# A change to a kernel

A Trainium2 kernel in raw Bass. Each change is traced through the code before it is run; then its result is given, and at the end why.

## The inputs

From the reference program:

~~~python
D_MODEL = 1024
BATCH = 1
SEQ = 512
DEPTH = 1
D_MIX = D_MODEL
HEAD_DIM = 64
ATTN_HEADS = (D_MIX // 2) // HEAD_DIM
ATTN_DIM = ATTN_HEADS * HEAD_DIM
CONV_DIM = D_MIX - ATTN_DIM
CONV_K = 3
IDX_HEADS = 8
IDX_DIM = 64
IDX_SCALE = (IDX_DIM ** -0.5) * (IDX_HEADS ** -0.5)
TOPK_KEYS_MAX = 256
QUERY_BLOCK = 128
ROPE_THETA = 500000.0
ROPE_DIM = HEAD_DIM // 4
N_EXPERTS = 64
TOP_K_EXPERTS = 8
EXPERT_DIM = 256
SHARED_DIM = 256
ROUTED_SCALE = 2.5
DISPATCH_BLOCK = 128
EPS = 1e-6
IN_SPLITS = (CONV_DIM, CONV_DIM, CONV_DIM, ATTN_DIM, ATTN_DIM, ATTN_DIM,
             IDX_HEADS * IDX_DIM, IDX_DIM, IDX_HEADS)
IN_COLS = sum(IN_SPLITS)
DEPTH_2 = 2
CHUNK = 64
Q_BLOCK = 128
N_MIXERS = 2
N_A = (DEPTH_2 + 1) // 2
N_B = DEPTH_2 // 2
MLA_HEADS = 8
MLA_NOPE = 128
MLA_ROPE = 64
MLA_V = 128
MLA_Q_RANK = 384
MLA_KV_RANK = 256
MLA_IN = MLA_Q_RANK + MLA_KV_RANK + MLA_ROPE
ROPE_THETA_2 = 10000.0
DIFF_HEADS = 8
DIFF_HEAD_DIM = 64
DIFF_V = 2 * DIFF_HEAD_DIM
def setup_inputs(seed=0):
    out = dict(first_inputs(seed))
    for name, value in second_inputs(seed + 1).items():
        if name != "x":
            out[name + "_2"] = value
    return out
def setup_inputs(seed=0):
    import zlib
    import numpy as np
    out = dict(_drawn_inputs(seed))
    spreads = {}
    factors = {'q_norm_g': 8.0,
     'k_norm_g': 8.0,
     'kidx_norm_g': 5.12,
     'mla_g_q_2': 8.0,
     'mla_g_kv_2': 8.0,
     'diff_lam_k1_2': 2.908,
     'diff_lam_q2_2': 56.472,
     'diff_lam_k2_2': 200.0,
     'diff_g_sub_2': 70.75}
    for name, (base, spread) in spreads.items():
        noise = np.random.default_rng([zlib.crc32(name.encode()), seed]).standard_normal(out[name].shape)
        drawn = base * np.exp(spread * noise) if base else spread * noise
        out[name] = __import__('jax').numpy.asarray(drawn.astype(out[name].dtype))
    for name, factor in factors.items():
        out[name] = (out[name] * factor).astype(out[name].dtype)
    return out
~~~

## The kernel

This version passes the check below. Parts that the changes do not touch are left out, as marked.

~~~python
from contextlib import ExitStack
import numpy as np
import concourse.bass as bass
from concourse import mybir
ALU = mybir.AluOpType
ACT = mybir.ActivationFunctionType
AX_X = mybir.AxisListType.X
F32 = mybir.dt.float32
F32R = mybir.dt.float32r
I32 = mybir.dt.int32
P = 128
D = 1024
S = 512
DT = D // P
NB = S // P
HD = 64
# ... lines 17 to 47 left out
def tiles_of(ms, ks, per_chunk):
# ... lines 49 to 56 left out
    for a in range(0, len(flat), whole):
        out.append([(u, k, t, f, l) for t, (u, k, f, l) in enumerate(flat[a:a + whole])])
# ... lines 59 to 78 left out
def build(nc, wstream, wada, cvec, consts, cols, rbias, positions, wexp, wrouter, lists, xT, out, first=True, second=True):
    with ExitStack() as ctx:
        sems = {}
        def sem(name):
            if name not in sems:
                sems[name] = ctx.enter_context(nc.semaphore(name))
            return sems[name]
# ... lines 86 to 116 left out
        PS = ctx.enter_context(nc.psum_tensor("PS", [P, 8, 512], F32))
# ... lines 118 to 249 left out
        def linear(name, pattern, loops, units, rhs, evac_act, evac_dve, act_incs=None, before=(), extra_dve=None,
                   ready=None, chunk0=None, rhs_u=None, extra_pe=None, extra_act=None, k_ready=None, late_pe=None,
# ... lines 252 to 257 left out
            for x, u in enumerate(inner):
                finished[u0 + u] = (unit_done, inner_at[0] + x + 1, len(inner))
            for c, tiles in enumerate(pattern):
# ... lines 261 to 266 left out
            for c, tiles in enumerate(pattern):
# ... lines 268 to 285 left out
            def _(pe):
                if ready:
                    pe.wait_ge(*ready)
                def body(i):
                    for c, tiles in enumerate(pattern):
# ... lines 291 to 294 left out
                        for w, (u, k, t, f, l) in enumerate(tiles):
# ... lines 296 to 374 left out
            def _(dve):
# ... lines 376 to 378 left out
                def body(i):
                    for c in range(n):
# ... lines 381 to 384 left out
                        if extra_dve:
                            extra_dve(dve, c, i)
# ... lines 387 to 400 left out
        def layer_norm(per, eps, gain, bias, high=None, low=None, whole_before=None):
# ... lines 402 to 562 left out
            hooks = dict(extra_pe=pe_hook, late_pe=pe_late, extra_act=act_hook, extra_dve=dve_hook)
# ... lines 564 to 718 left out
        def token_major(name, chunks, xh, xl, dst, extra_dve=None, extra_act=None, extra_pe=None, free=None, banks=(2, 3, 4, 5), ready=()):
# ... lines 720 to 722 left out
            def _(pe):
                for w in ready:
                    pe.wait_ge(*w)
                for c in range(chunks):
                    ci = c0 + c
                    pe.wait_ge(split_done, ci + 1)
                    for kk in range(2):
                        k = 2 * c + kk
                        for tb in range(NB):
                            r = slice(tb * P, tb * P + P)
                            w = slice(kk * 512, kk * 512 + 512)
                            mm = three_pass(PS[:, banks[tb], :], xh(k)[:, r], xl(k)[:, r],
# ... lines 735 to 739 left out
            def _(act):
# ... lines 741 to 745 left out
                if free:
                    act.wait_ge(*free)
                for tb in range(NB):
                    nc.scalar.activation(dst(tb), PS[:, banks[tb], :], ACT.Copy).then_inc(evac, 1)
            @stage("dve")
            def _(dve):
                for c in range(chunks):
                    split_dve(dve, c0 + c + AHEAD)
                    if extra_dve:
                        extra_dve(dve, c)
# ... lines 756 to 821 left out
        if first:
# ... lines 823 to 959 left out
            QI = place("QI", [P, 4, S], 13312)
# ... lines 961 to 966 left out
            SC = place("SC", [P, 3, S], 17408)
            Ea = place("Ea", [P, 3, 1, S], 17408)
            ACC = place("ACCI", [P, 3, S], 18944)
            CVh = place("CVh", [P, 4, S], 20480, F32R)
            CVT = place("CVT", [P, S], 22528)
            WI = place("WI", [P, NB, 8], 23040)
            M8 = place("M8", [P, 8], 23072)
            RS = place("RS", [P, 2, NB, 2], 23080)
            RW = place("RW", [P, S], 22528)
            heads_in, in0 = tally("head_gain", 14)
            (summed, sm0), (rooted, ro0), (inverted, ve0) = (tally("head_" + x, 9) for x in ("sums", "root", "squares"))
            (turned, tu0), (roped, rp0) = tally("head_rotated", 13), tally("head_done", 13)
            def source(u):
                return KI[:] if u == 0 else WIT[:] if u == 1 else QI[:, u - 2, :] if u < 6 else K1[:, u - 6, :] if u < 10 \
                    else Q1[:, u - 10, :]
            def normed(u):
                return 0 if u == 0 else u - 5
            def roped_at(u):
                return 0 if u == 0 else u - 1
            def in1_evac(act, u, i, b, g):
                unit_wait(act, g, i, 14)
                if u == 0 or u >= 6:
                    n = normed(u)
                    if n >= 2:
                        act.wait_ge(summed, sm0 + n - 1)
                    nc.scalar.activation(sq[:, n % 2, :], PS[:, b, :], ACT.Square)
                    gain = col("ki_g") if u == 0 else col("k_g") if u < 10 else col("q_g")
                    nc.scalar.activation(source(u), PS[:, b, :], ACT.Identity, bias=const("zero"),
                                         scale=gain).then_inc(bank_free[b], 1)
                else:
                    nc.scalar.activation(source(u), PS[:, b, :], ACT.Copy).then_inc(bank_free[b], 1)
                act.drain().then_inc(heads_in, 1)
            def sums(pe, u):
                n = normed(u)
                pe.wait_ge(heads_in, in0 + u + 1)
                if n:
                    pe.wait_ge(rooted, ro0 + n)
                for tb in range(NB):
                    mm = nc.tensor.matmul(PS[:, 4, 8 * (n % 2) + 2 * tb:8 * (n % 2) + 2 * tb + 2],
                                          sq[:, n % 2, tb * P:(tb + 1) * P], const("headones")[:, 0:P:HD],
                                          start=True, stop=True)
                mm.then_inc(summed, 1)
            def spread(pe, u):
                n = normed(u)
                pe.wait_ge(sem("head_wide"), n + 1)
                for tb in range(NB):
                    nc.tensor.matmul(PS[:, 3, tb * P:(tb + 1) * P], RW[:, tb * P:(tb + 1) * P], const("ident"),
                                     start=True, stop=True)
            def rotate(pe, u):
                x = roped_at(u)
                pe.wait_ge(heads_in, in0 + u + 1)
                if x:
                    pe.wait_ge(roped, rp0 + x)
                if u == 0 or u >= 6:
                    spread(pe, u)
                nc.tensor.matmul(PS[:, 2, :], const("rot1"), source(u), start=True, stop=True).then_inc(turned, 1)
            def root(act, u):
                n = normed(u)
                act.wait_ge(summed, sm0 + n + 1)
                nc.scalar.activation(RS[:, n % 2, :, :].rearrange("p a b -> p (a b)"), PS[:, 4, 8 * (n % 2):8 * (n % 2) + 8],
                                     ACT.Sqrt, bias=const("eps6"), scale=1.0 / HD).then_inc(rooted, 1)
            def widen(act, u):
                n = normed(u)
                act.wait_ge(inverted, ve0 + n + 1)
                if n:
                    act.wait_ge(turned, tu0 + roped_at(u))
                nc.scalar.activation(RW[:].rearrange("p (a d) -> p a d", d=HD),
                                     RS[:, n % 2, :, :].rearrange("p a b -> p (a b)").unsqueeze(2).broadcast_to([P, 2 * NB, HD]),
                                     ACT.Copy).then_inc(sem("head_wide"), 1)
            def invert(dve, u):
                n = normed(u)
                dve.wait_ge(rooted, ro0 + n + 1)
                r = RS[:, n % 2, :, :].rearrange("p a b -> p (a b)")
                nc.vector.reciprocal(r, r).then_inc(inverted, 1)
            def rope(dve, u):
                x = roped_at(u)
                dve.wait_ge(turned, tu0 + x + 1)
                src = source(u)
                nc.vector.tensor_tensor(rstd[:], PS[:, 2, :], CS[:, 1, :], ALU.mult)
                nc.vector.tensor_tensor(src, src, CS[:, 0, :], ALU.mult)
                dve.drain()
                nc.vector.tensor_tensor(src, src, rstd[:], ALU.add)
                if u == 0 or u >= 6:
# ... lines 1050 to 1076 stand in the diff
                        op = nc.vector.tensor_scalar(ACC[:, j - 1, 0:w], SC[:, n % 3, 0:w], WI[:, j, h:h + 1], None,
                                                     ALU.mult)
                    else:
                        op = nc.vector.scalar_tensor_tensor(out=ACC[:, j - 1, 0:w], in0=SC[:, n % 3, 0:w],
# ... lines 1081 to 1087 stand in the diff
                w = P * (j + 1)
                acc = ACC[:, j - 1, 0:w]
                if r == 0:
                    dve.drain()
                    nc.vector.tensor_tensor(acc[:, w - P:w], acc[:, w - P:w], const("causal_fill"), ALU.add)
                    dve.drain()
                nc.vector.max(M8[:], acc)
                dve.drain()
                nc.vector.match_replace(acc, M8[:], acc, TAKEN)
                dve.drain()
                if r == 15:
                    nc.vector.tensor_scalar(SELM[:, j, 0:w], acc, -3.2e38, NEG, ALU.is_gt, ALU.mult)
                    dve.drain()
            def front_pe(pe, c):
                if c == 2:
                    sums(pe, 0)
                    pe.wait_ge(heads_in, in0 + 2)
                    for tb in range(NB):
                        mm = nc.tensor.transpose(PS[:, 3, tb * 8:tb * 8 + 8], WIT[0:8, tb * P:(tb + 1) * P],
                                                 const("ident")[0:8, 0:8])
                    mm.then_inc(sem("wi_t"), 1)
                if c == 4:
# ... lines 1110 to 1119 stand in the diff
                if 8 <= c <= 15:
                    root(act, c - 2)
                if c == 4:
# ... lines 1123 to 1130 stand in the diff
                if c == 3:
                    dve.wait_ge(sem("wi_t"), 1)
                    nc.vector.tensor_scalar(WI[:].rearrange("p a b -> p (a b)"), PS[:, 3, 0:32], IDX_SCALE, None, ALU.mult)
                    dve.wait_ge(sem("sin"), 1)
                    dve.drain()
                    invert(dve, 0)
                if c == 5:
# ... lines 1138 to 1145 stand in the diff
                    for n in range((c - 11) * 32 // 9, (c - 10) * 32 // 9):
                        top_round(dve, n)
                for n in range(16):
                    if ADA_HOOK[n] == c:
                        ada_late(dve, n)
            nothing = plain(None, 0)[0]
            linear("in1", tiles_of(14, 8, 8), 1, 14, ht, in1_evac, nothing, extra_pe=front_pe, extra_act=front_act,
                   extra_dve=lambda dve, c, i: front_dve(dve, c), k_ready=lambda pe, k: pe.wait_ge(norm_out, no0 + k + 1))
            conv_x, conv_u, conv_full, conv_high, conv_low = (sem("conv_" + x) for x in ("x", "u", "full", "high", "low"))
            def conv_load(act, t, b):
                if t:
                    act.wait_ge(conv_u, t)
                nc.scalar.activation(U[:], PS[:, b, :], ACT.Copy).then_inc(bank_free[b], 1)
                act.drain().then_inc(conv_x, 1)
            def conv_gate(dve, t, b):
                dve.wait_ge(conv_x, t + 1)
                nc.vector.tensor_tensor(U[:], PS[:, b, :], U[:], ALU.mult).then_inc(bank_free[b], 1)
                dve.drain()
            def conv_taps(dve, t):
                w = [col("conv_w", 4 * k + t) for k in range(3)]
                nc.vector.tensor_scalar(GT[:], U[:], w[2], None, ALU.mult)
                dve.drain()
                nc.vector.scalar_tensor_tensor(out=GT[:, 1:S], in0=U[:, 0:S - 1], scalar=w[1], in1=GT[:, 1:S],
                                               op0=ALU.mult, op1=ALU.add)
                dve.drain()
                nc.vector.scalar_tensor_tensor(out=GT[:, 2:S], in0=U[:, 0:S - 2], scalar=w[0], in1=GT[:, 2:S],
                                               op0=ALU.mult, op1=ALU.add)
                dve.drain().then_inc(conv_u, 1)
            def conv_out(dve, t, b):
                if t:
                    dve.wait_ge(conv_high, t)
                nc.vector.tensor_tensor(CVT[:], PS[:, b, :], GT[:], ALU.mult).then_inc(bank_free[b], 1)
                dve.drain().then_inc(conv_full, 1)
            def cv0_act(act, u, i, b, g):
                if u == 0:
                    unit_wait(act, g, i, 2)
                    conv_load(act, 0, b)
            def cv0_dve(dve, u, i, b, g):
                if u == 1:
                    unit_wait(dve, g, i, 2)
                    conv_gate(dve, 0, b)
                    conv_taps(dve, 0)
            linear("cv0", tiles_of(2, 8, 8), 1, 2, ht, cv0_act, cv0_dve, extra_pe=lambda pe, c: front_pe(pe, 14 + c),
                   extra_act=lambda act, c: front_act(act, 14 + c), extra_dve=lambda dve, c, i: front_dve(dve, 14 + c))
            v1_in = token_major("v1", 4, Hh, Hl, lambda tb: V1[:, tb, :], extra_pe=lambda pe, c: front_pe(pe, 16 + c),
                                extra_act=lambda act, c: front_act(act, 16 + c),
                                extra_dve=lambda dve, c: front_dve(dve, 16 + c), free=(roped, rp0 + 13), banks=(4, 5, 6, 7))
            cv1 = CHUNK_AT["cv1"]
            cu0 = unit_at[0]
            unit_at[0] += 10
            def cv_bank(f):
                return (cu0 + f) % 2
            def fill_pe(pe, s):
                f, part = s // 3, s % 3
                if f >= 10:
                    return
                ci = cv1 + f
                if part == 0:
                    pe.wait_ge(split_done, ci + 1)
                    pe.wait_ge(bank_free[cv_bank(f)], (cu0 + f) // 2 + 1)
                for k in (range(0, 3), range(3, 6), range(6, 8))[part]:
                    r = slice(k * P, k * P + P)
                    mm = three_pass(PS[:, cv_bank(f), :], wh[:, ci % RING, r], wl[:, ci % RING, r], *ht(k), k == 0, k == 7)
                if part == 2:
                    mm.then_inc(chunk_used, 1)
            def fill_act(act, s):
                f, part = s // 3, s % 3
                if part == 0 and f < 10:
                    split_act(act, cv1 + f + AHEAD)
                if part == 0 and 1 <= f <= 10 and (f - 1) % 3 == 1:
                    act.wait_ge(chunk_used, cv1 + f + RING)
                    conv_load(act, (f + 1) // 3, cv_bank(f - 1))
                if part == 1 and 1 <= f <= 10 and (f - 1) % 3 == 0:
                    t = (f - 1) // 3
                    act.wait_ge(conv_full, t + 1)
                    nc.scalar.activation(CVh[:, t, :], CVT[:], ACT.Copy).then_inc(conv_high, 1)
            def fill_dve(dve, s):
                f, part = s // 3, s % 3
                if s < 16:
                    top_round(dve, 32 + s)
                if s in ADA_LATE:
                    ada_late(dve, ADA_LATE[s])
                if part == 0 and f < 10:
                    split_dve(dve, cv1 + f + AHEAD)
                if part == 0 and 1 <= f <= 10 and (f - 1) % 3 == 2:
                    dve.wait_ge(chunk_used, cv1 + f + RING)
                    conv_gate(dve, f // 3, cv_bank(f - 1))
                if part == 1 and 1 <= f <= 10 and (f - 1) % 3 == 2:
                    conv_taps(dve, f // 3)
                if part == 0 and 1 <= f <= 10 and (f - 1) % 3 == 0:
                    dve.wait_ge(chunk_used, cv1 + f + RING)
                    conv_out(dve, (f - 1) // 3, cv_bank(f - 1))
                if part == 2 and 1 <= f <= 10 and (f - 1) % 3 == 0:
                    t = (f - 1) // 3
                    dve.wait_ge(conv_high, t + 1)
                    nc.vector.tensor_tensor(CVl[:, t, :], CVT[:], CVh[:, t, :].bitcast(F32),
                                            ALU.subtract).then_inc(conv_low, 1)
            def a1_ready(pe):
                pe.wait_ge(*v1_in)
                pe.wait_ge(roped, rp0 + 13)
            heads_out = attention("a1", 8, 1, HD,
                      lambda h, m: [(Q1[(h % 2) * HD:(h % 2) * HD + HD, h // 2, :],
                                     K1[(h % 2) * HD:(h % 2) * HD + HD, h // 2, :])],
                      lambda h, kb: V1[:, kb, h * HD:(h + 1) * HD],
                      lambda h, j: Oh[(h % 2) * HD:(h % 2) * HD + HD, h // 2, j * P:(j + 1) * P],
                      lambda h, j: Ol[(h % 2) * HD:(h % 2) * HD + HD, h // 2, j * P:(j + 1) * P],
                      lambda dve, h, j, w, m: SELM[:, j, 0:w] if j else const("causal"), HD ** -0.5, Ea, Pta, S2a,
                      block_major=True, base=2,
                      ready_pe=a1_ready, fill_pe=fill_pe, fill_act=fill_act, fill_dve=fill_dve)
            @stage("dve")
            def _(dve):
                dve.wait_ge(ada_used, 36)
                a = COL_AT["b_ada"][0]
                nc.vector.tensor_tensor(cond[:, 16:40], adac[:, 16:40], C[:, a + 16:a + 40], ALU.add)
                dve.drain()
                g = COL_AT["norm2_g"][0]
                nc.vector.scalar_tensor_tensor(out=amul[:, 8:16], in0=cond[:, 32:40], scalar=1.0, in1=C[:, g:g + 8],
                                               op0=ALU.add, op1=ALU.mult)
                dve.drain()
            WR = place("WR", [P, DT, E], 19456)
            RB = place("RB", [P, E], 19968)
            LC = place("LC", [P, 448], 20032)
            @stage("sp")
            def _(sp):
                sp.wait_ge(*heads_out)
                for g in range(2):
                    sp.dma_start(ada_g[:, 4 * g:4 * g + 4, :], wada[40 + 4 * g:44 + 4 * g].rearrange("c p n -> p c n")
                                 ).then_inc(ada_in[g], 16)
                sp.dma_start(WR[:], wrouter).then_inc(sem("wr_in"), 16)
                sp.dma_start(RB[:], rbias).then_inc(sem("wr_in"), 16)
# ... lines 1276 to 1314 left out
            linear("wout1", tiles_of(8, 8, 8), 1, 8,
                   lambda k: (CVh[:, k, :], CVl[:, k, :]) if k < 4 else (Oh[:, k - 4, :], Ol[:, k - 4, :]),
                   *residual(8, gate=lambda u: cond[:, 16 + u:17 + u]), k_ready=wout_ready,
                   extra_dve=lambda dve, c, i: ada_gate(dve, c), extra_act=wout_act, extra_pe=wout_pe)
# ... lines 1319 to 1667 left out
            linear("shared", one, 1, 12, ht, ga, shared_dve, rhs_u=shared_rhs, k_ready=shared_ready,
                   extra_dve=shared_hook, first_dve=shared_first, already=1)
# ... lines 1670 to 2221 left out
        if second:
# ... lines 2223 to 2328 left out
            linear("mla_in", tiles_of(6, 8, 8), 1, 6, ht, *plain(lambda u, i: LAT[:, u, :], 6),
                   k_ready=lat_ready, extra_pe=lat_pe, extra_act=lat_act,
                   extra_dve=lambda dve, c, i: lat_dve(dve, c))
# ... lines 2332 to 2340 left out
            linear("uk", tiles_of(8, 2, 8), 1, 8, lambda k: (LATh[:, k, :], LATl[:, k, :]),
                   *plain(lambda u, i: KN[:, u, :], 8), ready=(lat_l, ll0 + 2), extra_pe=uk_pe, extra_act=uk_act)
# ... lines 2343 to 2351 left out
            token_major("uv0", 1, lambda k: LATh[:, k, :], lambda k: LATl[:, k, :], lambda tb: VM[:, tb, 0, :],
                        extra_dve=uv_dve, extra_act=uv_act)
# ... lines 2354 to 2368 left out
            linear("uq", uq, 1, 12, lambda k: (LATh[:, 2 + k, :], LATl[:, 2 + k, :]),
                   *plain(lambda u, i: q_tile(u), 12), ready=(lat_l, ll0 + 5), extra_pe=uq_pe,
                   extra_dve=lambda dve, c, i: uq_dve(dve, c))
            vm_in = token_major("uv1", 1, lambda k: LATh[:, k, :], lambda k: LATl[:, k, :], lambda tb: VM[:, tb, 1, :],
                                extra_dve=lambda dve, c: rope_add(dve, 4))
# ... lines 2374 to 2389 left out
            heads2 = attention("a2", 8, 1, P,
                      lambda h, m: [(QN[:, h, :], KN[:, h, :]),
                                    (QN[(h % 2) * HD:(h % 2) * HD + HD, 8 + h // 2, :],
                                     LAT[(h % 2) * HD:(h % 2) * HD + HD, 2, :])],
# ... lines 2394 to 2399 left out
            linear("mla_out", tiles_of(8, 8, 8), 1, 8, ht, *evac, ready=heads2, **hooks)
# ... lines 2401 to 2432 left out
            def slope_act(act, s_):
                h = 0 if s_ == 0 else s_ // 4 + 1
                if (s_ == 0 or s_ % 4 == 1) and h < 8:
                    for g in (0, 1) if s_ == 0 else (h,) if h > 1 else ():
                        if g >= 2:
                            act.wait_ge(sem("att_masked"), al_used + 2 * 4 * (g - 1))
                        nc.scalar.activation(ALH[:, g % 2, :], const("alibi"), ACT.Copy,
                                             scale=-(2.0 ** (-float(g + 1))) * HD ** 0.5).then_inc(alibi_in, 1)
# ... lines 2441 to 2448 left out
            vd_in = token_major(("dv1", CHUNK_AT["dv"] + 4), 4, Hh, Hl, lambda tb: VD[:, tb, 1, :], banks=(6, 7, 0, 1),
                                ready=[(bank_free[0], du), (bank_free[1], du)])
# ... lines 2451 to 2502 left out
            attention("a3", 8, 2, P,
                      lambda h, m: [(QD[m * HD:m * HD + HD, h, :], QD[m * HD:m * HD + HD, 8 + h, :])],
                      lambda h, kb: VD[:, kb, h // 4, (h % 4) * P:(h % 4) * P + P],
                      lambda h, j: OD[:, h, j * P:(j + 1) * P], None,
                      slope, HD ** -0.5, Ed, Ptd, S2d, ready_pe=a3_ready, fill_act=head_act,
# ... lines 2508 to 2580 left out
def constants():
# ... lines 2582 to 2588 left out
    put("headones", (i[:, None] // HD) == (i[None, :] // HD))
    r1 = np.zeros((P, P))
    r2 = np.zeros((P, P))
    for b in (0, HD):
# ... lines 2593 to 2614 left out
    for b in (0, HD):
# ... lines 2616 to 2682 left out
def columns(a):
# ... lines 2684 to 2698 left out
    for i, s in enumerate(("lam_q1", "lam_k1", "lam_q2", "lam_k2")):
# ... lines 2700 to 2730 left out
~~~

## The check

Each version is built for the chip and then run in the instruction-level simulator with its race detector on. The run must end, and the outputs must be finite and agree with the reference within bounds. A version can fail by a data race, a semaphore race, a deadlock, NaN or inf, wrong values, a read of memory that it has not written, or a refusal by the build. The simulator fills memory that was never written with NaN and refuses most reads of bytes that still belong to an earlier tile. The race detector takes semaphore waits and drains, with what follows from them, as order. Queue order serves between TensorE's matmuls and transposes, except in the row-tile case below; on another engine it does not order a compute instruction's write after an earlier compute instruction's read, whatever the distance. It also counts as data races, when nothing orders them, two engines on one PSUM bank and 32-partition quadrant, reads included; two matmuls from different row tiles of one tiling mode into one bank and quadrant; and two Pool instructions in which different Q7 cores both read or both write the same 16 partitions, the cores being counted from each operand's start partition. A wait on an engine's compute instruction covers its earlier compute instructions. Most reads of SBUF or PSUM bytes last written under another tensor's name are refused, padding included.

## Change 1, to the kernel above

~~~diff
--- before.py
+++ after.py
@@ -1050,27 +1050,40 @@
                     dve.drain()
                     nc.vector.tensor_tensor(src, src, PS[:, 3, :], ALU.mult)
                 dve.drain().then_inc(roped, 1)
-            def index_scores(pe, t):
-                pe.wait_ge(roped, rp0 + 1 + t + 1)
-                n = 6 * t
-                for h in (2 * t, 2 * t + 1):
-                    for j in range(1, NB):
-                        if n >= 3:
-                            pe.wait_ge(sem("rel"), n - 2)
-                        b = (h % 2) * HD
-                        nc.tensor.matmul(PS[:, 5 + n % 3, 0:P * (j + 1)], QI[b:b + HD, t, j * P:(j + 1) * P],
+            INDEX_PAIRS = [(1, 0), (2, 0), (1, 1), (2, 1), (1, 2), (2, 2), (1, 3), (2, 3), (3, 0), (3, 1), (3, 2), (3, 3)]
+            INDEX_AT = {6: (0, 1), 7: (2, 3), 8: (4, 5), 9: (6,), 10: (7,), 11: (8,), 12: (9,), 13: (10,), 14: (11,)}
+            def index_place(p, e):
+                w = P * (INDEX_PAIRS[p][0] + 1)
+                return PS[:, (7, 3)[e] if p in (0, 2, 4) else 5 + e, 0:w]
+            def index_order(c):
+                return [(p, e) for e in range(2) for p in INDEX_AT[c]]
+            def index_count(p, e):
+                c = next(c for c in INDEX_AT if p in INDEX_AT[c])
+                return 2 * INDEX_AT[c][0] + index_order(c).index((p, e)) + 1
+            def index_scores(pe, c):
+                for p in INDEX_AT[c]:
+                    j, t = INDEX_PAIRS[p]
+                    if p == INDEX_AT[c][0]:
+                        pe.wait_ge(roped, rp0 + 1 + t + 1)
+                    if p >= 2:
+                        pe.wait_ge(sem("rel"), index_count(p - 2 if p < 6 else p - 1, 1))
+                    for e in range(2):
+                        b = e * HD
+                        nc.tensor.matmul(index_place(p, e), QI[b:b + HD, t, j * P:(j + 1) * P],
                                          KI[b:b + HD, 0:P * (j + 1)], start=True, stop=True).then_inc(sem("idx"), 1)
-                        n += 1
-            def index_relu(act, t):
-                for n in range(6 * t, 6 * t + 6):
-                    w = P * (n % 3 + 2)
-                    act.wait_ge(sem("idx"), n + 1)
+            def index_relu(act, c):
+                for p, e in index_order(c):
+                    n = index_count(p, e) - 1
+                    w = P * (INDEX_PAIRS[p][0] + 1)
+                    act.wait_ge(sem("idx"), 2 * p + e + 1)
                     if n >= 3:
                         act.wait_ge(sem("rel_used"), n - 2)
-                    nc.scalar.activation(SC[:, n % 3, 0:w], PS[:, 5 + n % 3, 0:w], ACT.Relu).then_inc(sem("rel"), 1)
-            def index_add(dve, t):
-                for n in range(6 * t, 6 * t + 6):
-                    h, j = n // 3, n % 3 + 1
+                    nc.scalar.activation(SC[:, n % 3, 0:w], index_place(p, e), ACT.Relu).then_inc(sem("rel"), 1)
+            def index_add(dve, c):
+                for x, (p, e) in enumerate(index_order(c)):
+                    n = index_count(p, e) - 1
+                    j, t = INDEX_PAIRS[p]
+                    h = 2 * t + e
                     w = P * (j + 1)
                     dve.wait_ge(sem("rel"), n + 1)
                     if h == 0:
@@ -1081,7 +1094,7 @@
                                                             scalar=WI[:, j, h:h + 1], in1=ACC[:, j - 1, 0:w],
                                                             op0=ALU.mult, op1=ALU.add)
                     op.then_inc(sem("rel_used"), 1)
-                    if n % 3 == 2:
+                    if p == INDEX_AT[c][-1]:
                         dve.drain()
             def top_round(dve, n):
                 j, r = n // 16 + 1, n % 16
@@ -1110,10 +1123,12 @@
                     rotate(pe, 0)
                 if 7 <= c <= 14:
                     sums(pe, c - 1)
+                if c == 9:
+                    pe.wait_ge(sem("rel"), index_count(5, 1))
                 if 5 <= c <= 16:
                     rotate(pe, c - 3)
-                if 6 <= c <= 9:
-                    index_scores(pe, c - 6)
+                if c in INDEX_AT:
+                    index_scores(pe, c)
             def front_act(act, c):
                 if c == 3:
                     root(act, 0)
@@ -1123,8 +1138,8 @@
                     widen(act, 0)
                 if 9 <= c <= 16:
                     widen(act, c - 3)
-                if 7 <= c <= 10:
-                    index_relu(act, c - 7)
+                if c - 1 in INDEX_AT:
+                    index_relu(act, c - 1)
             def front_dve(dve, c):
                 if 8 <= c <= 15:
                     invert(dve, c - 2)
@@ -1138,8 +1153,8 @@
                     rope(dve, 0)
                 if 6 <= c <= 17:
                     rope(dve, c - 4)
-                if 7 <= c <= 10:
-                    index_add(dve, c - 7)
+                if c - 1 in INDEX_AT:
+                    index_add(dve, c - 1)
                 if c == 10:
                     dve.wait_ge(sem("consts_late"), 16)
                 if 11 <= c <= 19:
~~~

### Trace

**Step 1. Hunks in order.**
- Hunk 1 replaces the head-by-head score loops with twelve pairs (j, t), spread over hooks 6 to 14. It touches QI, KI, SC, PSUM banks 7, 3, 5, 6 (formerly 5, 6, 7) and semaphores `idx`, `rel`, `rel_used`, `roped`.
- Hunk 2 changes the drain condition in `index_add`, which concerns ACC.
- Hunk 3 adds a PE wait on `rel` at c == 9 before `rotate`, and calls `index_scores` for c in 6..14.
- Hunk 4 calls `index_relu(c - 1)` in ACT hooks 7 to 15.
- Hunk 5 calls `index_add(c - 1)` in DVE hooks 7 to 15.

**Step 2. Numbering.** For chunk 6, `index_order` gives (0,0),(1,0),(0,1),(1,1), counts 1 to 4. Chunk 7 gives counts 5 to 8 and chunk 8 gives 9 to 12. From chunk 9 there is one pair per chunk: (6,0)=13, (6,1)=14, up to (11,0)=23, (11,1)=24. `2 * INDEX_AT[c][0]` is 4 for chunk 7, 12 for chunk 9 and 22 for chunk 14, so counts are contiguous. On PE, `idx` rises p-outer, e-inner, and ACT waits for `2 * p + e + 1`; for (1,0) that is 3, the third matmul. Matmuls complete in program order, by the Trainium skill's TensorE page, so the value names the right producer.

**Step 3. Bank reuse inside the scores.** Even pairs 0, 2, 4 use 7 and 3; the others use 5 and 6. Does p=2 overwrite bank 3 before its relu? It waits for `rel` >= count(0,1) = 3, which includes (0,0) and (0,1). p=3 waits 4. p=6 waits count(5,1) = 12, p=7 waits 14, p=11 waits 22. Each covers the last reader of its banks. Row tile e=0 has only banks 7 and 5, and e=1 only 3 and 6, so the two 64-row tiles never share a bank here.

**Step 4. Bank 3 against its other users.** The first score there, p=0 e=1 at hook 6, follows `pe.wait_ge(roped, rp0 + 1 + t + 1)` = rp0+2, which comes after `rope(dve, 0)` read bank 3. The WIT transposes were read at DVE hook 3, earlier still. `spread(6)` at hook 9 writes bank 3 after `rel` >= 12; its last score reader, (4,1), is count 11. That side holds.

**Step 5. Is there a cycle at hook 9?** PE waits there for `rel` 12, from ACT hook 9. ACT hook 9 first runs `root(7)`, needing `sums(7)` from PE hook 8, then `widen(6)`, needing `inverted` from DVE hook 8 and `turned` tu0+5, from `rotate(5)` at PE hook 8. Then relu n=11 needs `rel_used` 9, from DVE hook 9. DVE hook 9 runs `invert(7)`, then `rope(5)`, whose rotation was at PE hook 8, then the adds. None needs PE past this wait. At hook 10, `rel` 14 needs relu n=13, which waits `rel_used` 11, available from DVE hook 9. At hook 14, `rel` 22 needs n=21 and `rel_used` 19, from DVE hook 13. No cycle is visible in the printed hooks.

**Step 6. ACC and SC.** In chunk 6 the DVE order writes ACC[0], ACC[1], drains at p=1, adds to ACC[0], ACC[1], and drains again. From chunk 9 every add is followed by a drain. h is 0 for p=0, 1 and 8, so each ACC row begins with the `tensor_scalar`. ACC[0] ends at DVE hook 10 (p=6), before round 0 at hook 11. ACC[1] ends at hook 11, before round 16 at hook 15. ACC[2] ends at hook 15, before round 32 in attention. SC slot n%3 is guarded by `rel_used` >= n-2. Ea aliases SC, now read until DVE hook 15; ACT waits in v1 for `roped` rp0+13, signalled after a drain in DVE hook 17, before going on to attention. These reads are covered for ACT.

**Step 7. Who next writes banks 5 and 6?** The last scores, p=11, are issued at PE hook 14 into banks 5 and 6. `index_relu(14)` reads them in ACT hook 15. The next writer is v1's `token_major` with `banks=(4, 5, 6, 7)`. Its PE loop waits for `split_done`, then issues matmuls at once to `PS[:, banks[tb], :]` for tb 0 to 3. The printed loop reaches those before any `extra_pe` call, so PE hook 16 comes after the first writes. `ready` is empty in this call, and `free=(roped, rp0 + 13)` is an ACT wait only.

So the question is whether something PE waited on up to hook 15 covers relu counts 23 and 24.
- Hook 14's `rel` wait is 22.
- Hook 15's `rotate(12)` waits `roped` rp0+11. DVE hook 15 signals that in `rope(11)`, before `index_add(14)` waits for `rel` 23 and 24.
- Hook 15's `spread(12)` waits `head_wide` 8. ACT hook 15 signals that in `widen(12)`, and `front_act` calls `index_relu` after `widen`. The wait therefore covers `root(13)` on bank 4, but not the two later relus.
- `head_wide` 9 at hook 16 would cover them, but it follows v1's first chunk.

**Step 8. Could `split_done` cover them?** It counts splits made AHEAD chunks early: `split_dve(dve, c0 + c + AHEAD)` precedes `extra_dve` in `token_major`, and `fill_act` also splits first. With a lead of at least one and that order, the split for v1's first chunk stands before hook 15's index work. AHEAD and `linear`'s ACT loop are left out, so a covering order is not excluded entirely. cv0's bank tokens concern banks 0 and 1, with their evacuations ahead of this point as far as printed.

**Step 9. What the old schedule had.** Its last relu was in ACT hook 10, so later `head_wide` waits put it before v1. Moving it to hook 15 behind `widen(12)` loses that cover.

**Step 10. Weighing.** The numbering, drains, bank 3 hand-over and hook 9 wait hold. The uncovered access is PE's first v1 matmuls into banks 5 and 6 against ACT's relu reads of p=11 in the same banks and quadrants. A race detector that goes by waits should report it whatever the timing. The Trainium skill's PSUM page also makes it a bank collision if the accesses overlap. The forecast is a data race, with the unseen split order as the remaining doubt.

Verdict before the run: it fails with a data race (chance of passing: 14 in 100).

### Result

The version failed with a data race.

~~~text
PsumBankConflict: PSUM bank conflict (core 0): PE WRITE(PS) and the earlier Activation READ(PS) both use PSUM bank 5, partitions 0-31, and nothing orders them: the earlier instruction is Activation instruction #108 and engine PE is only synchronized with Activation instructions through #107.
Prior Instruction I-10864 : ACT Activation wait:S[rel_used]>=20 out=[dt.float32@SC_73_set+512:[[1536, 128], [1, 512]]] in=[dt.float32@PS_set+2560:[[4096, 128], [1, 512]], 0, 1, 0] func=ActivationFunctionType.Relu  update:S[rel]++1
Current Instruction I-805 :  PE Matmult out=[dt.float32@PS_set+2560:[[4096, 128], [1, 512]]] in=[dt.float32r@wh_set:[[4096, 128], [1, 512]], dt.float32r@HTh_set+128:[[4096, 128], [1, 128]]] start_tensor_calc=True stop_tensor_calc=False tile_size=(128, 128) tile_position=(0, 0) 
~~~

## Trying a fix

Step 7 found this. The earlier instruction is pair 11's relu on bank 5: its `rel_used` >= 20 gives n = 22, count 23. The current one is v1's tb = 1 matmul. PE must wait for count 24 before v1, covering bank 6 too.

~~~diff
--- before.py
+++ after.py
@@ -1205,5 +1205,6 @@
             v1_in = token_major("v1", 4, Hh, Hl, lambda tb: V1[:, tb, :], extra_pe=lambda pe, c: front_pe(pe, 16 + c),
                                 extra_act=lambda act, c: front_act(act, 16 + c),
-                                extra_dve=lambda dve, c: front_dve(dve, 16 + c), free=(roped, rp0 + 13), banks=(4, 5, 6, 7))
+                                extra_dve=lambda dve, c: front_dve(dve, 16 + c), free=(roped, rp0 + 13), banks=(4, 5, 6, 7),
+                                ready=[(sem("rel"), index_count(11, 1))])
             cv1 = CHUNK_AT["cv1"]
             cu0 = unit_at[0]
~~~

`token_major` waits for `ready` on PE before its first matmul, and `rel` 24 covers both last relus and every earlier ACT read of banks 4 to 7. Those relus need `idx` 23 and 24, which PE hook 14 gives before this wait, and `rel_used` 20 and 21, which DVE hook 14 gives, so no cycle is visible. The remaining doubt is a later fault in attention, such as Ea over SC, or left-out lines that use memory the longer schedule keeps live. Chance of passing: 86 in 100.

The patched version passed the check.

The run confirms that a wait on all 24 relus before v1's first matmul gives the missing order, without deadlock; the patched version was not run on a chip. It cures the fault and keeps the change whole. It gives up any overlap of v1's first matmuls, those into banks 4 and 7 too, with the last relus. "which DVE hook 14 gives" holds for `rel_used` 21; 20 comes at DVE hook 13.

## Why change 1 failed

The rule is the check's: two engines on one PSUM bank and 32-partition quadrant, reads included, are a data race when nothing orders them. The Trainium skill's PSUM page agrees: a TensorE write and a ScalarE read there at once raise `PSUM_COLLISION`, with wrong data. An early matmul would also overwrite unread scores, so a chip is exposed. Before the change the last relu stood in ACT hook 10, and later `head_wide` waits covered it.

The trace in hindsight. The forecast was right. Steps 7 and 9 decided it, and both hold. Step 8 rested on left-out lines (AHEAD, `linear`'s ACT loop) and leaned toward no cover from `split_done`; the result settles that for bank 5, PE being synchronized only through #107. Step 7's same claim for bank 6, pair (11, 1), is not named by the message, but the patched version's wait for count 24 covers it too. Step 5's finding of no cycle at hook 9 is borne out, since the patched version keeps that wait and passes.

To carry over. When reads of a PSUM bank are moved later in a schedule, find the next stage that writes that bank and the exact wait on its engine that covers the last moved read, including reads issued just after the instruction whose semaphore it waits on.
